# A change to a kernel

A Trainium2 kernel in Tile. Each change is traced through the code before it is run; then its result is given, and at the end why.

## The inputs

From the reference program:

~~~python
D_MODEL = 1024
BATCH = 1
SEQ = 1024
DEPTH = 1
RET_HEADS = 4
RET_QK_DIM = 128
RET_V_DIM = 256
RET_CHUNK = 128
RET_QK_W = RET_HEADS * RET_QK_DIM
RET_V_W = RET_HEADS * RET_V_DIM
NA_HEADS = 8
NA_HEAD_DIM = 64
NA_W = NA_HEADS * NA_HEAD_DIM
GRID_W = 64
NA_WIN_ROWS = 8
NA_WIN_COLS = 16
NA_Q_BLOCK_COLS = 16
NA_K_BLOCK_COLS = 32
NA_REL_ROWS = 2 * NA_WIN_ROWS - 1
NA_REL_COLS = 2 * NA_WIN_COLS - 1
D_FF = 2816
RMS_EPS = 1e-6
ROPE_BASE = 10000.0
NEG_INF = -1e30
MIX_SPLITS = (RET_QK_W, RET_QK_W, RET_V_W, RET_V_W, NA_W, NA_W, NA_W, D_MODEL, D_MODEL)
MIX_IN_W = sum(MIX_SPLITS)
kernel_name = "hybrid_retention_natten_macaron_block"
_drawn_inputs = setup_inputs
def setup_inputs(seed: int = 0) -> dict:
    key = jax.random.key(seed)
    ks = jax.random.split(key, 20)
    f32 = jnp.float32
    def w(k, shape, fan_in):
        return jax.random.normal(k, (DEPTH,) + shape, f32) * (fan_in ** -0.5)
    def gain(k):
        return 1.0 + 0.05 * jax.random.normal(k, (DEPTH, D_MODEL), f32)
    gamma0 = 1.0 - 2.0 ** (-5.0 - np.arange(RET_HEADS, dtype=np.float32))
    logit0 = jnp.asarray(np.log(gamma0 / (1.0 - gamma0)), f32)
    return {
        "x": jax.random.normal(ks[0], (BATCH, SEQ, D_MODEL), f32),
        "ffn1_pre_norm": gain(ks[1]),
        "ffn1_w_in": w(ks[2], (D_MODEL, 2 * D_FF), D_MODEL),
        "ffn1_w_out": w(ks[3], (D_FF, D_MODEL), D_FF),
        "ffn1_post_norm": gain(ks[4]),
        "mix_pre_norm": gain(ks[5]),
        "w_mix_in": w(ks[6], (D_MODEL, MIX_IN_W), D_MODEL),
        "ret_decay_fwd": logit0[None] + 0.1 * jax.random.normal(ks[7], (DEPTH, RET_HEADS), f32),
        "ret_decay_bwd": logit0[None] + 0.1 * jax.random.normal(ks[8], (DEPTH, RET_HEADS), f32),
        "na_rel_bias": 0.02 * jax.random.normal(ks[9], (DEPTH, NA_HEADS, NA_REL_ROWS, NA_REL_COLS), f32),
        "w_ret_out": w(ks[10], (RET_V_W, D_MODEL), RET_V_W),
        "w_na_out": w(ks[11], (NA_W, D_MODEL), NA_W),
        "w_mix_out": w(ks[12], (D_MODEL, D_MODEL), D_MODEL),
        "mix_post_norm": gain(ks[13]),
        "ffn2_pre_norm": gain(ks[14]),
        "ffn2_w_in": w(ks[15], (D_MODEL, 2 * D_FF), D_MODEL),
        "ffn2_w_out": w(ks[16], (D_FF, D_MODEL), D_FF),
        "ffn2_post_norm": gain(ks[17]),
    }
def setup_inputs(seed=0):
    import zlib
    import numpy as np
    out = dict(_drawn_inputs(seed))
    spreads = {}
    factors = {'na_rel_bias': 8.0, 'ffn2_post_norm': 3.635}
    for name, (base, spread) in spreads.items():
        noise = np.random.default_rng([zlib.crc32(name.encode()), seed]).standard_normal(out[name].shape)
        drawn = base * np.exp(spread * noise) if base else spread * noise
        out[name] = __import__('jax').numpy.asarray(drawn.astype(out[name].dtype))
    for name, factor in factors.items():
        out[name] = (out[name] * factor).astype(out[name].dtype)
    return out
~~~

## The kernel

This version passes the check below. Parts that the changes do not touch are left out, as marked.

~~~python
from contextlib import ExitStack
import numpy as np
import concourse.bass as bass
import concourse.tile as tile
from concourse import mybir
from concourse.masks import make_identity
from concourse._compat import with_exitstack
F32 = mybir.dt.float32
F32R = mybir.dt.float32r
AF = mybir.ActivationFunctionType
ALU = mybir.AluOpType
AX = mybir.AxisListType
PSUM = bass.MemoryType.PSUM
DRAM = bass.MemoryType.DRAM
P = 128
D = 1024
S = 1024
KT = D // P
TT = S // P
DFF = 2816
FT = DFF // P
EPS = 1e-6
RH = 4
NHP = 4
# ... lines 25 to 31 stand in the diff
class Core:
    def __init__(self, tc, const, wpool, psum, dram):
        self.tc, self.nc = tc, tc.nc
        self.const, self.wpool, self.psum, self.dram = const, wpool, psum, dram
        nc = self.nc
        self.ident = const.tile([P, P], F32, name="ident")
        make_identity(nc, self.ident)
        self.mhalf = const.tile([P, 8], F32, name="mhalf")
        nc.gpsimd.memset(self.mhalf, -0.5)
        self.small = None
    def split(self, h, l, src, scale=None, eng=None):
        nc = self.nc
        hf = h.bitcast(F32)
        if scale is None:
            nc.scalar.copy(h, src)
            (eng or nc.vector).tensor_tensor(l, src, hf, ALU.subtract)
        else:
            nc.scalar.activation(h, src, AF.Copy, scale=scale)
            nc.vector.scalar_tensor_tensor(l, src, scale, hf, op0=ALU.mult, op1=ALU.subtract)
    def store(self, dst, src):
        self.nc.gpsimd.dma_start(dst, src)
    def raw(self, src, n=D):
        raw = self.wpool.tile([P, D], F32, tag="wraw", name="wraw", bufs=3)
        self.nc.sync.dma_start(raw[:, :n], src)
        return raw
    def piece(self, src, eng=None):
        h = self.wpool.tile([P, 512], F32R, tag="wh", name="wh", bufs=8)
        l = self.wpool.tile([P, 512], F32R, tag="wl", name="wl", bufs=8)
        self.split(h, l, src, eng=eng)
        return h, l
# ... lines 62 to 72 stand in the diff
        r = self.small.tile([P, 8], F32, tag="rstd", name="rstd", bufs=4)
        self.nc.gpsimd.tensor_tensor(r[:, :n], ms, self.mhalf[:, :n], ALU.pow)
        return r
    def norm_T(self, x, gain, t, pool, put, ss=None):
        nc = self.nc
        xn = pool.tile([P, D], F32, tag="tmp", name="tmp", bufs=3)
        if ss is None:
# ... lines 80 to 83 left out
        with self.tc.high_priority(offset=100):
            nc.vector.tensor_scalar(ss[:, 2:3], ss[:, 0:1], ss[:, 1:2], EPS, ALU.add, ALU.add)
# ... lines 86 to 90 left out
    def flip(self, halves, t, put, tag="pt", bufs=2):
# ... lines 92 to 101 left out
    def out_proj(self, nk, lhs, wload, done, groups=((0, 1, 2), (3, 4, 5), (6, 7)), tail=3, lag=8, space=3):
# ... lines 103 to 113 left out
        for toks in groups:
            banks = {t: [self.bank() for _ in range(2)] for t in toks}
# ... lines 116 to 121 left out
            for t in toks:
                for k, a, w in last:
                    one(t, k, a, w)
                f = done(t, banks[t])
                if f is not None:
                    left.append([max(lag, max([e[0] for e in left], default=-space) + space), f])
        return [f for _, f in left]
class Filler:
    def __init__(self, gen):
        self.gen, self.marks = gen, set()
    def step(self):
        m = next(self.gen, "end")
        if m == "end":
            return False
# ... lines 136 to 142 stand in the diff
    def until(self, mark):
        while mark not in self.marks:
            assert self.step()
    def drain(self):
        while self.step():
            pass
class Ep:
    def __init__(self, c, pool, post, pre, half, resid, dst, put):
        self.c, self.pool, self.half, self.resid, self.dst, self.put = c, pool, half, resid, dst, put
        nc = c.nc
        self.post = pool.tile([P, D], F32, tag="gpost", name="gpost", bufs=1)
        nc.sync.dma_start(self.post, post)
        self.pre = None
        if pre is not None:
            self.pre = pool.tile([P, D], F32, tag="gpre", name="gpre", bufs=1)
            nc.sync.dma_start(self.pre, pre)
    def __call__(self, t, banks):
        c, nc = self.c, self.c.nc
        y = self.pool.tile([P, D], F32, tag="tmp", name="tmp", bufs=3)
        x = self.pool.tile([P, D], F32, tag="epx", name="epx", bufs=2)
        nc.sync.dma_start(x, self.resid(t))
        ss = c.small.tile([P, 3], F32, tag="ss3", name="ss3", bufs=6)
        f = 4.0 if self.half else 1.0
        for b in range(2):
            nc.scalar.activation(y[:, b * 512:(b + 1) * 512], banks[b], AF.Square,
                                 scale=(1.0 / 16.0 if self.half else 1.0 / 32.0), accum_out=ss[:, b:b + 1])
        nc.vector.tensor_scalar(ss[:, 2:3], ss[:, 0:1], ss[:, 1:2], f * EPS, ALU.add, ALU.add)
        r = c.rstd(ss[:, 2:3], 1)
        sx = c.small.tile([P, 3], F32, tag="ss3", name="ss3", bufs=6)
        for b in range(2):
            bs = slice(b * 512, (b + 1) * 512)
            nc.vector.scalar_tensor_tensor(y[:, bs], banks[b], r[:, 0:1], self.post[:, bs],
                                           op0=ALU.mult, op1=ALU.mult)
            (nc.gpsimd if t > 5 else nc.vector).tensor_tensor(x[:, bs], y[:, bs], x[:, bs], ALU.add)
            if self.pre is not None:
                nc.scalar.activation(y[:, bs], x[:, bs], AF.Square, scale=1.0 / 32.0, accum_out=sx[:, b:b + 1])
        (nc.sync.dma_start if self.pre is None else c.store)(self.dst(t), x)
        if self.pre is not None:
            return c.norm_T(x, self.pre, t, self.pool, self.put, sx)
class Winograd:
    NAMES = ("a11", "a12", "a22", "s1", "s2", "s3", "s4")
    def __init__(self, c, pools, tmp, bufs, spill=None):
        self.c, self.tmp, self.spill, self.s3_on_pool = c, tmp, spill, ()
        self.pools, self.bufs, self.ops = dict(zip(self.NAMES, (pools[i] for i in (0, 0, 1, 2, 2, 2, 2)))), bufs, {}
# ... lines 187 to 193 left out
    def put(self, t, g, pt):
# ... lines 195 to 203 left out
        if g == 0:
# ... lines 205 to 208 left out
            eng = nc.gpsimd if t in self.s3_on_pool else nc.vector
            eng.tensor_tensor(self.s3, h1, self.a21, ALU.subtract)
            eng.tensor_tensor(self.s3, self.s3, l1, ALU.add)
            return
        a21, s3 = self.a21, self.s3
        s1 = a21 if self.spill is None else tmp()
        c.split(*self.part("a22", ts), pt)
        nc.vector.tensor_tensor(s1, pt, a21, ALU.add)
        c.split(*self.part("s3", ts), s3)
        nc.vector.tensor_tensor(s3, pt, s3, ALU.subtract)
        c.split(*self.part("s1", ts), s1)
        c.split(*self.part("s2", ts), s3)
        nc.gpsimd.tensor_tensor(s3, h2, s3, ALU.subtract)
        nc.gpsimd.tensor_tensor(s3, s3, l2, ALU.add)
        return lambda: c.split(*self.part("s4", ts), s3, eng=nc.gpsimd)
def xslice(xop):
    def f(k, h):
        s = slice(h * 512, (h + 1) * 512)
# ... lines 227 to 242 stand in the diff
            g = self.c.raw(self.srcs[i][0])
            self.begun[i] = []
            for j, a in enumerate(("a11", "a12")):
                self.begun[i].append(self.c.bank())
                b = self.c.piece(g[:, j * 512:(j + 1) * 512])
                ah, al = self.x.op(a)
                for k in range(4):
                    self.c.mm3(self.begun[i][j], [p[:, k * P:(k + 1) * P] for p in b], (ah[:, k], al[:, k]),
                               k == 0, k == 3)
                    yield
    def lead(self, save=None, between=(), on_pool=()):
        n = self.held + self.saved
        for i in (*range(self.held, n), *range(self.held)):
            if i in self.begun:
                continue
            g = self.c.raw(self.srcs[i][0])
            eng = self.c.nc.gpsimd if i in on_pool else None
            ps = [self.product("a11", g[:, :512], eng), self.product("a12", g[:, 512:], eng)]
            if between:
                f = between.pop(0)()
                if f is not None:
                    between.append(f)
            if i >= self.held:
                sb = [save(), save()]
                for a, b in zip(sb, ps):
                    for p, s in self.pieces(a):
                        self.c.nc.scalar.copy(p, b[:, s])
                ps = sb
            self.begun[i] = ps
    @staticmethod
    def pieces(a):
        a = a if isinstance(a, list) else [a]
        n = 512 // len(a)
        return [(p, slice(j * n, (j + 1) * n)) for j, p in enumerate(a)]
    def behind(self, e):
# ... lines 278 to 284 stand in the diff
        b11, b21, b12, b22 = g[:, :512], g[:, 512:], u[:, :512], u[:, 512:]
        t1, t3, t4 = b11, b12, b21
        t2 = c.wpool.tile([P, 512], F32, tag="t2", name="t2", bufs=1)
        p1 = self.begun[i][0] if i in self.begun else self.product("a11", b11)
        c11 = out(0)
        for p, s in self.pieces(p1):
            nc.scalar.copy(c11[:, s], p)
        self.behind(tt(t1, b12, b11, ALU.subtract))
        tt(t2, b22, t1, ALU.subtract)
# ... lines 294 to 303 stand in the diff
        self.last = tt(c21, p7, c12, ALU.add).ins
        p5 = self.product("s1", t1)
        c22 = out(3)
        tt(c22, p5, c21, ALU.add)
        tt(c12, p5, c12, ALU.add)
        done(3)
        tt(t4, b21, t2, ALU.subtract)
        p4 = self.product("a22", t4)
        tt(c21, p4, c21, ALU.add)
        done(1)
        p3 = self.product("s4", b22)
        tt(c12, p3, c12, ALU.add)
        done(2)
def ffn_in(c, pairs, pool, put):
    nc = c.nc
    for i in range(FT):
# ... lines 320 to 332 stand in the diff
        self.c, self.tmp, self.dst = c, tmp, dst
    def __call__(self, i, gt):
        c, eng, j = self.c, self.c.nc.gpsimd, i // 2
        if i % 2 == 0:
            self.a11, self.a21 = gt[:, 512:], gt[:, :512]
            return
        a11, a21, a12, a22 = self.a11, self.a21, gt[:, 512:], gt[:, :512]
        s = [self.tmp.tile([P, 4, P], F32, tag="cmb", name="cmb", bufs=4).rearrange("p k t -> p (k t)")
             for _ in range(4)]
        for o, a, b, op in ((0, a21, a22, ALU.add), (2, a11, a21, ALU.subtract), (1, a22, s[2], ALU.subtract),
                            (3, a12, s[1], ALU.subtract)):
# ... lines 344 to 349 stand in the diff
    def __call__(self, src):
        p = self.pools[self.n % len(self.pools)]
        self.n += 1
        r = p.tile([P, 512], F32, tag="graw", name="graw", bufs=self.raws[p is not self.pools[0]])
        self.c.nc.sync.dma_start(r, src)
        a = [p.tile([P, 512], F32R, tag=g, name=g, bufs=self.pools.count(p)) for g in ("gh", "gl")]
        self.c.split(*a, r)
# ... lines 357 to 363 stand in the diff
        ss = [c.small.tile([P, 6], F32, tag="ss4", name="ss4", bufs=TT) for _ in range(TT)]
        self.ss = [(s[:, :3], s[:, 3:]) for s in ss]
    def gains(self):
        for g, src in zip((self.post, self.pre), self.src):
            if g is not None:
                self.c.nc.sync.dma_start(g, src)
    def square(self, t, b, h, junk, out=None, eng=None):
        c = self.c
        c.nc.scalar.activation(junk, h, AF.Square, scale=1.0 / 16.0, accum_out=self.ss[t][0][:, b:b + 1])
        (eng or c.nc.gpsimd).tensor_tensor(h if out is None else out, h, self.post[:, b * 512:(b + 1) * 512], ALU.mult)
    def steps(self, t, x, halves):
        c, nc = self.c, self.c.nc
        ss, sx = self.ss[t]
        nc.vector.tensor_scalar(ss[:, 2:3], ss[:, 0:1], ss[:, 1:2], 4.0 * EPS, ALU.add, ALU.add)
        r = c.rstd(ss[:, 2:3], 1)
        yield
        for b, h in enumerate(halves):
            bs = slice(b * 512, (b + 1) * 512)
            nc.vector.scalar_tensor_tensor(x[:, bs], h, r[:, 0:1], x[:, bs], op0=ALU.mult, op1=ALU.add)
            nc.sync.dma_start(self.dst(t)[:, bs], x[:, bs])
            if self.pre is not None:
                nc.scalar.activation(h, x[:, bs], AF.Square, scale=1.0 / 32.0, accum_out=sx[:, b:b + 1])
        yield
        if self.pre is None:
            return
        nc.vector.tensor_scalar(sx[:, 2:3], sx[:, 0:1], sx[:, 1:2], EPS, ALU.add, ALU.add)
        r = c.rstd(sx[:, 2:3], 1)
        for b, h in enumerate(halves):
# ... lines 392 to 432 stand in the diff
        tt(q[1][:, u], b, q[0][:, u], ALU.add)
    def p5(u, b):
        nc.scalar.copy(q[2][:, u], b)
    def p7(u, b):
        tt(q[3][:, u], b, q[1][:, u], ALU.add)
        def more():
            xload(u)
            add(q[1][:, u], q[1][:, u], q[2][:, u], ALU.add)
            add(q[2][:, u], q[3][:, u], q[2][:, u], ALU.add)
            ep.square(u, 1, q[2][:, u], spare[u])
        later.extend((more, None))
    def p4(u, b):
        tt(q[3][:, u], b, q[3][:, u], ALU.add)
        ep.square(u, 0, q[3][:, u], b)
        later.extend(stages(u, (q[3][:, u], q[2][:, u])))
    def stages(t, halves):
        g = ep.steps(t, xs[t], halves)
        f = []
        return [lambda: next(g), lambda: next(g)] + [
            lambda: f.append(next(g)), lambda: f[0](*(("ps", 6) if i < 6 else ("pt", 2)))] * (ep.pre is not None)
    def p2(u, b):
        tt(q[0][:, u], b, q[0][:, u], ALU.add)
        ep.square(4 + u, 0, q[0][:, u], b)
    def p3(u, b):
        e = tt(q[1][:, u], b, q[1][:, u], ALU.add)
        out = q[1][:, u] if ep.pre is not None else q[3][:, u]
        ep.square(4 + u, 1, q[1][:, u], b if ep.pre is not None else spare[2 + u % 2], out, nc.vector if u == 3 else nc.gpsimd)
        g = ep.steps(4 + u, xs[4 + u], (q[0][:, u], out))
        next(g)
        rest.append(g)
        if u > 0:
            with c.tc.issue_after(e.ins):
                next(rest[u - 1])
        if u == 3:
            next(g)
        if ep.pre is not None:
# ... lines 469 to 506 stand in the diff
            side[n]()
        if n in xloads:
            xload(xloads[n])
        if later and i > 3:
# ... lines 511 to 513 left out
        if k == 0:
            banks = {u: c.bank() if i % 2 == 0 or u < 2 else c.bank("pt", 2) for u in range(4)}
        ab = operands.pop(n)
        if i == len(products) - 1 and k >= NK - 4:
            last.append((k, *ab))
        else:
            for u in range(4):
                one(u, k, *ab)
        if k == NK - 1:
            operand(n + 2)
# ... lines 524 to 530 stand in the diff
    def lhs(k, toks):
        n = len(toks) * P
        p0 = toks[0] * P
        raw = pool.tile([P, 384], F32, tag="graw", name="graw", bufs=2)
        h = pool.tile([P, 384], F32R, tag="gh", name="gh", bufs=3)
        l = pool.tile([P, 384], F32R, tag="gl", name="gl", bufs=3)
        c.nc.sync.dma_start(raw[:, :n], src(k)[:, p0:p0 + n])
        c.split(h[:, :n], l[:, :n], raw[:, :n])
        return {t: (h[:, j * P:(j + 1) * P], l[:, j * P:(j + 1) * P]) for j, t in enumerate(toks)}
    return lhs
def na_cores(c, pool, d, bias, fill, n0, n1, n2, side={}):
    nc = c.nc
    kop, qraw, qop, vop, ots, bts = {}, {}, {}, {}, {}, {}
    def qload(hp):
        qraw[hp] = [pool.tile([P, S], F32, tag="qraw", name="qraw", bufs=2) for _ in range(2)]
# ... lines 546 to 554 left out
    def load(hp):
        kr = pool.tile([P, S], F32, tag="kraw", name="kraw", bufs=1)
        nc.sync.dma_start(kr, d["nk"][hp])
        kop[hp] = [pool.tile([P, S], F32R, tag=f"k{e}", name=f"k{e}", bufs=2) for e in range(2)]
        for e in range(2):
            es, es_ = slice(64 * e, 64 * e + 64), slice(64 - 64 * e, 128 - 64 * e)
            for b in range(2):
                bs = slice(b * 512, b * 512 + 512)
                c.split(kop[hp][e][es, bs], kop[hp][e][es_, bs], kr[es, bs], eng=nc.gpsimd if hp and b else None)
# ... lines 564 to 625 left out
    for i in range(n + 2):
# ... lines 627 to 640 left out
        if 1 <= i <= n:
            hp, _, _, cb = units[i - 1]
# ... lines 643 to 645 left out
        if i >= 2:
            hp, _, rg, cb = units[i - 2]
# ... lines 648 to 651 left out
class Decays:
    def __init__(self, c, pool, logits, tabs):
        nc = c.nc
        t = pool.tile([P, 8, 6], F32, name="dect")
        x = pool.tile([P, 8], F32, name="decx")
        nc.sync.dma_start(x, logits)
        a, e, z, w, s, lg = (t[:, :, i] for i in range(6))
        nc.vector.tensor_scalar(a, x, -1.0, None, ALU.mult)
        nc.vector.tensor_tensor(a, a, x, ALU.min)
        nc.scalar.activation(e, a, AF.Exp)
        nc.vector.tensor_scalar(w, e, 2.0, None, ALU.add)
        nc.vector.reciprocal(w, w)
        nc.vector.tensor_tensor(z, e, w, ALU.mult)
        nc.vector.tensor_tensor(w, z, z, ALU.mult)
        nc.vector.memset(s, 1.0 / 17.0)
        for n in (15, 13, 11, 9, 7, 5, 3, 1):
            nc.vector.tensor_tensor(s, s, w, ALU.mult)
            nc.vector.tensor_scalar(s, s, 1.0 / n, None, ALU.add)
        nc.vector.tensor_tensor(s, s, z, ALU.mult)
        nc.vector.tensor_scalar(lg, x, 0.0, None, ALU.min)
        nc.vector.scalar_tensor_tensor(lg, s, -2.0, lg, op0=ALU.mult, op1=ALU.add)
        self.lg = lg
        tb = pool.tile([P, 4], F32, name="dectb")
        nc.sync.dma_start(tb, tabs[:, 256:260])
        df = pool.tile([P, 2, P], F32, name="decd")
        nc.sync.dma_start(df.rearrange("p a b -> p (a b)"), tabs[:, :256])
        self.qd = pool.tile([P, 2, RH], F32, name="decq")
        self.kd = pool.tile([P, 2, RH], F32, name="deck")
        self.gc = pool.tile([P, 2, RH], F32, name="decg")
        self.dm = pool.tile([P, RH, P], F32, name="decm")
        for b in range(2):
            ls = lg[:, 4 * b:4 * b + 4]
            nc.vector.tensor_scalar(self.qd[:, b], ls, tb[:, b:b + 1], None, ALU.mult)
            nc.vector.tensor_scalar(self.kd[:, b], ls, tb[:, 2 + b:3 + b], None, ALU.mult)
            nc.vector.tensor_scalar(self.gc[:, b], ls, 128.0, None, ALU.mult)
        for h in range(RH):
            nc.vector.tensor_scalar(self.dm[:, h], df[:, 0], lg[:, h:h + 1], None, ALU.mult)
            nc.vector.scalar_tensor_tensor(self.dm[:, h], df[:, 1], lg[:, 4 + h:5 + h], self.dm[:, h],
                                           op0=ALU.mult, op1=ALU.add)
        for q in (self.qd, self.kd, self.gc, self.dm):
            nc.scalar.activation(q, q, AF.Exp)
        for q in (self.kd, self.dm):
            nc.vector.tensor_scalar(q, q, RET_SCALE, None, ALU.mult)
# ... lines 695 to 699 left out
def ret_cores(c, pool, spool, d, dec, fill, n):
    nc = c.nc
    NC = TT
    def load(h):
        raw = {}
        for q in "kq":
            raw[q] = pool.tile([P, S], F32, tag=f"{q}raw", name=f"{q}raw", bufs=1)
            nc.sync.dma_start(raw[q], d[f"r{q}"][h])
        return raw
# ... lines 709 to 736 left out
    def update(h, b, kd, cc, v, old, new):
        up = c.bank()[:, :256]
# ... lines 739 to 772 left out
    def store(h, cc, yn):
        cs = slice(cc * P, (cc + 1) * P)
        rg = spool.tile([P, 2, P], F32, tag="rg", name="rg", bufs=2)
        nc.sync.dma_start(rg, d["rg"][2 * h:2 * h + 2, :, cs].rearrange("k p t -> p k t"))
        pt = c.bank("pt", 2)
        for j in range(2):
            nc.tensor.transpose(pt[:, j * P:(j + 1) * P], yn[:, j * P:(j + 1) * P], c.ident)
        nc.vector.tensor_tensor(rg, pt[:, :256].rearrange("p (k t) -> p k t", k=2), rg, ALU.mult)
        c.store(d["ry"][2 * h:2 * h + 2, :, cs].rearrange("k p t -> p k t"), rg)
    left = []
    raw = load(0)
# ... lines 784 to 786 left out
    for h in range(RH):
# ... lines 788 to 801 left out
        raw = load(h + 1) if h + 1 < RH else None
# ... lines 803 to 835 left out
    for e in left:
        fill(n[8])
        store(*e)
@with_exitstack
def trunk_layer(ctx: ExitStack, tc, x, g1a, w1i, w1o, g1b, gma, wmt, wnv, wrv, logits, dtab, rope, bias,
                wro, wno, wmo, gmb, g2a, w2i, w2o, g2b, out):
    nc = tc.nc
    const = ctx.enter_context(tc.tile_pool(name="const", bufs=1))
    wpool = ctx.enter_context(tc.tile_pool(name="w", bufs=1))
    psum = ctx.enter_context(tc.tile_pool(name="psum", bufs=1, space=PSUM))
    dram = ctx.enter_context(tc.tile_pool(name="dram", bufs=1, space=DRAM))
    edge = ctx.enter_context(tc.tile_pool(name="edge", bufs=1, side="right"))
    c = Core(tc, const, wpool, psum, dram)
    c.small = const
    edge.tile([P, 120], F32, name="edge")
    const.tile([P, 8], F32, name="pad")
# ... lines 852 to 857 stand in the diff
        "nq": dt("nq", [NHP, P, S]), "nk": dt("nk", [NHP, P, S]), "nv": dt("nv", [16, 64, 512]), "nvg": dt("nvg", [4, 4, P, 512]),
        "no": dt("no", [NHP, P, S]), "rq": dt("rq", [RH, P, S]), "rk": dt("rk", [RH, P, S]),
        "rv": dt("rv", [TT, P, D]), "rg": dt("rg", [8, P, S]), "ry": dt("ry", [8, P, S]),
        "sr": dt("sr", [8, P, S]), "sn": dt("sn", [8, P, S]), "z": dt("z", [8, P, S]), "m": dt("m", [8, P, S]),
# ... lines 862 to 865 left out
    def pool(stack, name, side="left"):
        return stack.enter_context(tc.tile_pool(name=name, bufs=1, side=side))
# ... lines 868 to 870 left out
    with tc.tile_pool(name="norm1", bufs=1) as ep:
        g = ep.tile([P, D], F32, tag="gpre", name="gpre", bufs=1)
        nc.sync.dma_start(g, g1a)
        for t in range(TT):
            xt = ep.tile([P, D], F32, tag="epx", name="epx", bufs=3)
            nc.sync.dma_start(xt, x[t * P:(t + 1) * P, :])
            f = c.norm_T(xt, g, t, ep, wx.put)()
            if f is not None:
                f()
        fin = Pairs(c, wx, [(w1i[i], w1i[FT + i]) for i in LeftFactors.order], 3, 3)
# ... lines 881 to 886 stand in the diff
    x0pool = pool(right, "x0", "right")
    x1_stack = ExitStack()
    x1pool = pool(x1_stack, "x1", "right")
    wx = Winograd(c, (x0pool, x1pool, spool), None, (4, 4, 2, 8, 8, 8, 8), d["a21"])
# ... lines 891 to 902 stand in the diff
    a21 = []
    def xh(t, k):
        return a21 if (t, k) == (1, 0) else wx.op(("a11", "a12", None, "a22")[2 * t + k])
    def vproj(src, groups, done):
        for toks in groups:
            banks = {t: c.bank() for t in toks}
            for k in range(KT):
                if k % 2 == 0:
                    w = ahead.pop(k // 2) if k // 2 in ahead else c.load_w(src[k // 2])
                for t in toks:
                    tt = slice((t % 4) * P, (t % 4 + 1) * P)
                    c.mm3(banks[t], [q[:, k % 4, tt] for q in xh(t // 4, k // 4)], w[k % 2], k == 0, k == KT - 1)
                    yield
            for t in toks:
                done(t, banks[t])
# ... lines 918 to 925 left out
        def f(t, b):
            e = ev()
            nc.scalar.copy(e[:, :512], b)
            c.store(d["rv"][t][:, j * 512:(j + 1) * 512], e[:, :512])
# ... lines 930 to 936 left out
    def first():
# ... lines 938 to 949 left out
    with tc.tile_pool(name="pa", bufs=1) as pa:
        evpool[:] = [pa]
        fill.drain()
# ... lines 953 to 959 left out
        for i, (_, _, f, g, fn) in enumerate(jobs):
# ... lines 961 to 964 left out
            def done(j):
                h = j % 2
                if fn == "rotary":
                    rotate(turners[j], half(), parts[j], *tabs[h])
                elif fn is not None:
                    nc.scalar.activation(parts[j], parts[j], fn)
                c.store((f, g)[j // 2][:, h * 512:(h + 1) * 512], parts[j])
            mx.run(i, part, done)
            if i == 2:
                x1pool = pool(x1_stack, "x1b", "right")
                a21[:] = [x1pool.tile([P, 4, 512], F32R, name=f"a21{q}") for q in "hl"]
                for k in range(2):
                    raw = c.raw(d["a21"][:, 2 * k:2 * k + 2].rearrange("p k t -> p (k t)"))
# ... lines 978 to 989 left out
    def gate(i, dst, halves=(0, 1)):
# ... lines 991 to 1002 left out
    def products():
# ... lines 1004 to 1015 left out
        for i in range(4, 8):
            raw = c.raw(d["no"][i - 4])
# ... lines 1018 to 1034 left out
    with tc.tile_pool(name="na", bufs=1) as na:
# ... lines 1036 to 1038 left out
    with tc.tile_pool(name="ret", bufs=1) as ret:
# ... lines 1040 to 1044 left out
    fill.drain()
# ... lines 1046 to 1050 left out
    for k in range(KT):
        raw = c.raw(d["ry"][k])
        c.split(yop[0][k // 4][:, k % 4], yop[1][k // 4][:, k % 4], raw)
    for i0 in (0, 3, 6):
        tiles = range(i0, min(i0 + 3, 8))
        m, z, w, banks = {}, {}, {}, {}
# ... lines 1057 to 1069 left out
        for i in tiles:
            for k in range(KT if i0 > 0 else 0):
                one(i, k)
            for h in range(2):
                hs = slice(h * 512, (h + 1) * 512)
                nc.vector.tensor_tensor(m[i][:, hs], banks[i][h], m[i][:, hs], ALU.mult)
                nc.vector.tensor_tensor(m[i][:, hs], m[i][:, hs], z[i][:, hs], ALU.add)
            c.store(d["m"][i], m[i])
# ... lines 1078 to 1084 left out
    with tc.tile_pool(name="ep2", bufs=1) as ep:
        rest = c.out_proj(KT, stream(c, gs, lambda k: d["m"][k]), lambda k: c.load_w(wmo[k]),
                          Ep(c, ep, gmb, g2a, False, rows(x1), rows(x2), wx.put))
        fin = Pairs(c, wx, [(w2i[i], w2i[FT + i]) for i in LeftFactors.order], 3, 1)
        def save():
            return [gs.tile([P, 384], F32, tag=n, name=n, bufs=3)[:, :256] for n in ("gh", "gl")]
        fin.lead(save, rest)
# ... lines 1092 to 1107 stand in the diff
    f = np.float32
    i = np.arange(P)
    dtab = np.zeros((P, 260), f)
    dtab[:, :P] = np.maximum(i[None, :] - i[:, None], 0)
    dtab[:, P:256] = np.maximum(i[:, None] - i[None, :], 0)
    dtab[:, 256], dtab[:, 257], dtab[:, 258], dtab[:, 259] = i + 1, P - i, P - 1 - i, i
    inv = (f(1.0) / (f(10000.0) ** np.linspace(0.0, 1.0, 64, dtype=f))).astype(f)
    ang = (np.arange(S, dtype=f)[:, None] * inv[None, :]).astype(f).T
    cos, sin = np.cos(ang).astype(f), np.sin(ang).astype(f)
    rope = np.stack([np.concatenate([cos, cos]), np.concatenate([sin, -sin])], axis=1)
    return dtab, np.ascontiguousarray(rope)
def _bias_tiles(rel):
    out = np.empty((4, 6, P, 2, 384), np.float32)
    q = np.arange(P)
    k = np.arange(384)
    for rg in range(2):
        for v, cb in enumerate((0, 1, 3)):
            qr, qc = (8 * rg + q // 16)[:, None], (16 * cb + q % 16)[:, None]
            kr, kc = (4 * rg + k // 32)[None], (KEY_OFF[cb] + k % 32)[None]
            rs, ws = np.clip(qr - 4, 0, 8), np.clip(qc - 8, 0, 48)
            ok = (kr >= rs) & (kr < rs + 8) & (kc >= ws) & (kc < ws + 16)
            ri, ci = np.clip(kr - qr + 7, 0, 14), np.clip(kc - qc + 15, 0, 30)
            t = np.where(ok[None], rel[:, ri, ci], np.float32(-1e30))
            out[:, rg * 3 + v] = t.reshape(4, 2, P, 384).transpose(0, 2, 1, 3)
    return out
def _tiles_T(w, k):
# ... lines 1134 to 1140 stand in the diff
    a = {n: np.asarray(v)[0] for n, v in inputs.items()}
    def gain(n):
        return np.ascontiguousarray(np.broadcast_to(a[n][None], (P, D)))
    wm = a["w_mix_in"]
    wt = np.concatenate([wm[:, 0:1024], wm[:, 2048:4096], wm[:, 4608:6656]], axis=1)
    dtab, rope = _consts()
    logits = np.concatenate([a["ret_decay_fwd"], a["ret_decay_bwd"]])
    wno = _tiles_T(a["w_na_out"], 4).reshape(4, 2, P, 512).transpose(0, 2, 1, 3).reshape(4, P, D)
    arrays = [
        a["x"], gain("ffn1_pre_norm"), _tiles_T(a["ffn1_w_in"], KT), _quads(a["ffn1_w_out"]),
        gain("ffn1_post_norm"), gain("mix_pre_norm"), _tiles_T(wt, KT),
        wm[:, 4096:4608].reshape(4, 2, P, 512).transpose(0, 2, 1, 3).reshape(4, P, D),
        wm[:, 1024:2048].reshape(4, 2, P, 2, 512).transpose(3, 0, 2, 1, 4).reshape(2, 4, P, D), np.broadcast_to(logits[None], (P, 8)), dtab, rope,
        _bias_tiles(a["na_rel_bias"]), _tiles_T(a["w_ret_out"], KT), wno, a["w_mix_out"].reshape(KT, P, D),
# ... lines 1155 to 1161 stand in the diff
        feeds[f"in_{i}_dram"] = v
        args.append(nc.dram_tensor(f"in_{i}_dram", v.shape, mybir.dt.from_np(v.dtype), kind="ExternalInput").ap())
    args.append(nc.dram_tensor("out_0_dram", (S, D), F32, kind="ExternalOutput").ap())
    with tile.TileContext(nc) as tc:
        trunk_layer(tc, *args)
    r = _run(nc, [feeds], core_ids=[0])
    return r.results[0]["out_0_dram"].reshape(1, S, D)
~~~

## The check

Each version is built for the chip and then run in the instruction-level simulator with its race detector on. The run must end, and the outputs must be finite and agree with the reference within bounds. A version can fail by a data race, a semaphore race, a deadlock, NaN or inf, wrong values, a read of memory that it has not written, or a refusal by the build. The simulator fills memory that was never written with NaN and refuses most reads of bytes that still belong to an earlier tile. Tile gives a tile its slot at its first write; tiles of one tag take their slots in the order in which the code first writes them, while other ready work may be reordered; a deadlock over slots is found when the kernel is built.

## Change 1, to the kernel above

~~~diff
--- before.py
+++ after.py
@@ -25,7 +25,6 @@
 NA_FILL = (12, 2, 2)
 RET_FILL = (14, 2, 2, 4, 2, 3, 0, 1, 2)
 FLIP_FILL = (8, 8, 8, 8, 2)
-LOADS = (0, 2, 4, 6, 9, 12, 14, 17, 20, 23, 26, 29)
 NA_UNITS = ((0, 0, 0), (3, 1, 0), (1, 0, 1), (1, 0, 2), (4, 1, 1), (4, 1, 2), (2, 0, 3), (5, 1, 3))
 KEY_OFF = (0, 8, 24, 32)
 RET_SCALE = 128 ** -0.5
@@ -62,11 +61,11 @@
     def load_w(self, src):
         raw = self.raw(src)
         return [self.piece(raw[:, b * 512:(b + 1) * 512]) for b in range(2)]
-    def mm3(self, ps, a, b, start, stop):
+    def mm3(self, ps, a, b, start, stop, more=False):
         mm = self.nc.tensor.matmul
-        mm(ps, a[0], b[0], start=start, stop=False)
-        mm(ps, a[0], b[1], start=False, stop=False)
-        mm(ps, a[1], b[0], start=False, stop=stop)
+        mm(ps, a[0], b[0], start=start, stop=False, skip_group_check=more)
+        mm(ps, a[0], b[1], start=False, stop=False, skip_group_check=more)
+        mm(ps, a[1], b[0], start=False, stop=stop, skip_group_check=more)
     def bank(self, tag="ps", bufs=6):
         return self.psum.tile([P, 512], F32, tag=tag, name=tag, bufs=bufs)
     def rstd(self, ms, n):
@@ -136,7 +135,7 @@
         if m is not None:
             self.marks.add(m)
         return True
-    def __call__(self, n):
+    def __call__(self, n=1):
         for _ in range(n):
             if not self.step():
                 return
@@ -227,16 +226,19 @@
         return xop[0][k // 4][:, k % 4, s], xop[1][k // 4][:, k % 4, s]
     return f
 class Pairs:
-    def __init__(self, c, x, srcs, held, saved=0):
-        self.c, self.x, self.srcs, self.held, self.saved = c, x, srcs, held, saved
+    def __init__(self, c, x, srcs, held, saved=0, side=None):
+        self.c, self.x, self.srcs, self.held, self.saved, self.side = c, x, srcs, held, saved, side
         self.begun = {}
         self.last = None
-    def product(self, a, b, eng=None):
-        bank = self.c.bank()
+    def product(self, a, b, eng=None, onto=None):
+        bank = self.c.bank() if onto is None else onto
         ah, al = self.x.op(a)
         b = self.c.piece(b, eng)
         for k in range(4):
-            self.c.mm3(bank, [p[:, k * P:(k + 1) * P] for p in b], (ah[:, k], al[:, k]), k == 0, k == 3)
+            self.c.mm3(bank, [p[:, k * P:(k + 1) * P] for p in b], (ah[:, k], al[:, k]),
+                       onto is None and k == 0, k == 3, onto is not None)
+        if self.side is not None:
+            self.side()
         return bank
     def leads(self):
         for i in range(self.held):
@@ -278,7 +280,7 @@
         if self.last is not None:
             self.c.tc.add_manual_dep(e.ins, self.last.name, mybir.DependencyInfo(
                 mybir.DependencyClass.NoSync, mybir.DependencyReason.DATA), reason="order")
-    def run(self, i, out, done):
+    def run(self, i, out, done, chain=False):
         c, nc = self.c, self.c.nc
         tt = nc.vector.tensor_tensor
         g, u = (c.raw(a) for a in self.srcs[i])
@@ -294,10 +296,13 @@
         p6 = self.product("s2", t2)
         c12 = out(2)
         tt(c12, p6, c11, ALU.add)
-        p2 = self.begun[i][1] if i in self.begun else self.product("a12", b21)
-        for p, s in self.pieces(p2):
-            tt(c11[:, s], p, c11[:, s], ALU.add)
-        done(0)
+        if chain and i not in self.begun:
+            done(0, self.product("a12", b21, onto=p1))
+        else:
+            p2 = self.begun[i][1] if i in self.begun else self.product("a12", b21)
+            for p, s in self.pieces(p2):
+                tt(c11[:, s], p, c11[:, s], ALU.add)
+            done(0)
         self.behind(tt(t3, b22, b12, ALU.subtract))
         p7 = self.product("s3", t3)
         c21 = out(1)
@@ -320,13 +325,15 @@
         gate = [pool.tile([P, 512], F32, tag=f"c{j}", name=f"c{j}", bufs=2) for j in range(2)]
         gt = pool.tile([P, S], F32, tag="gt", name="gt", bufs=3)
         up = gt[:, :512], gt[:, 512:]
-        def done(j):
+        def done(j, src=None):
             if j < 2:
-                nc.scalar.activation(gate[j], gate[j], AF.Silu)
+                nc.scalar.activation(gate[j], gate[j] if src is None else src, AF.Silu)
             if j in (1, 2):
                 nc.vector.tensor_tensor(up[j % 2], gate[j % 2], up[j % 2], ALU.mult)
-        pairs.run(i, (*gate, *up).__getitem__, done)
+        pairs.run(i, (*gate, *up).__getitem__, done, True)
         put(i, gt)
+    pairs.side.drain()
+    pairs.side = None
 class LeftFactors:
     order = [j + h * FT // 2 for j in range(FT // 2) for h in range(2)]
     def __init__(self, c, tmp, dst):
@@ -344,6 +351,33 @@
             eng.tensor_tensor(s[o], a, b, op)
         for n, a in zip(Winograd.NAMES, (a11, a12, a22, *s)):
             c.store(self.dst[n][:, j * 512:(j + 1) * 512], a)
+def right_factors(c, pool, w_out, dst, first):
+    nc = c.nc
+    tt = nc.vector.tensor_tensor
+    for _ in range(first):
+        yield
+    for k in range(FT // 2):
+        g, u = (pool.tile([P, D], F32, tag="wq", name="wq", bufs=2) for _ in range(2))
+        t2 = pool.tile([P, 512], F32, tag="wt", name="wt", bufs=1)
+        nc.sync.dma_start(g, w_out[k, 0])
+        nc.sync.dma_start(u, w_out[k, 1])
+        b11, b21, b12, b22 = g[:, :512], g[:, 512:], u[:, :512], u[:, 512:]
+        yield
+        yield
+        yield
+        tt(b11, b12, b11, ALU.subtract)
+        c.store(dst["s1"][:, k * 512:(k + 1) * 512], b11)
+        yield
+        tt(t2, b22, b11, ALU.subtract)
+        c.store(dst["s2"][:, k * 512:(k + 1) * 512], t2)
+        yield
+        tt(b12, b22, b12, ALU.subtract)
+        c.store(dst["s3"][:, k * 512:(k + 1) * 512], b12)
+        yield
+        tt(b21, b21, t2, ALU.subtract)
+        c.store(dst["a22"][:, k * 512:(k + 1) * 512], b21)
+        yield
+        yield
 class Blocks:
     def __init__(self, c, pools, raws):
         self.c, self.pools, self.raws, self.n = c, pools, raws, 0
@@ -357,7 +391,7 @@
         return a
 class Epilogue:
     def __init__(self, c, pool, post, pre, resid, dst, put):
-        self.c, self.resid, self.dst, self.put = c, resid, dst, put
+        self.c, self.pool, self.resid, self.dst, self.put = c, pool, resid, dst, put
         self.src = post, pre
         self.post, self.pre = (None if g is None else pool.tile([P, D], F32, name=f"gain{i}")
                                for i, g in enumerate(self.src))
@@ -392,41 +426,18 @@
             bs = slice(b * 512, (b + 1) * 512)
             nc.vector.scalar_tensor_tensor(h, x[:, bs], r[:, 0:1], self.pre[:, bs], op0=ALU.mult, op1=ALU.mult)
         yield lambda *a: c.flip(halves, t, self.put, *a)
-def ffn_out(c, tiles, q, blocks, w_out, gl, ep, side={}):
+def ffn_out(c, xtiles, spare, q, blocks, w_out, fac, gl, ep, side={}):
     nc = c.nc
     NK = FT // 2
     tt, add = nc.vector.tensor_tensor, nc.gpsimd.tensor_tensor
-    spare = [t[2][:, 3] for b in tiles for t in b]
     later, rest, flips, xs = [], [], [], {}
-    def quad(k, i, j):
-        return tiles[i][j][k // 4][:, k % 4]
-    def load(i, j, n):
-        m = min(4, NK - 4 * n)
-        nc.sync.dma_start(tiles[i][j][n][:, :m], w_out[2 * i + j][:, n * 2048:n * 2048 + m * 512]
-                          .rearrange("p (k f) -> p k f", k=m))
     def xload(t):
-        if t < 4 or ep.pre is None:
-            tile = (tiles[0][1] + tiles[0][0])[t // 2]
-            xs[t] = tile[:, t % 2 * 2:t % 2 * 2 + 2].rearrange("p k f -> p (k f)")
-            nc.sync.dma_start(xs[t], ep.resid(t))
+        if t // 2 < len(xtiles):
+            xs[t] = xtiles[t // 2][:, t % 2 * 2:t % 2 * 2 + 2].rearrange("p k f -> p (k f)")
         else:
-            xs[t] = c.raw(ep.resid(t))
-    order = []
-    def sub(out, a, b):
-        e = nc.gpsimd.tensor_tensor(out, a, b, ALU.subtract).ins
-        if order:
-            c.tc.add_manual_dep(e, order[-1].name, mybir.DependencyInfo(
-                mybir.DependencyClass.NoSync, mybir.DependencyReason.DATA), reason="order")
-        order.append(e)
-    def t1(k):
-        sub(quad(k, 0, 0), quad(k, 0, 1), quad(k, 0, 0))
-    def t2(k):
-        sub(spare[k % 4], quad(k, 1, 1), quad(k, 0, 0))
-    def t3(k):
-        sub(quad(k, 0, 1), quad(k, 1, 1), quad(k, 0, 1))
-    def t4(k):
-        t2(k)
-        sub(quad(k, 0, 0), quad(k, 1, 0), spare[k % 4])
+            p, n = (ep.pool, "xr") if t < 7 else (c.wpool, "wraw")
+            xs[t] = p.tile([P, D], F32, tag=n, name=n, bufs=3)
+        nc.sync.dma_start(xs[t], ep.resid(t))
     def p1(u, b):
         nc.scalar.copy(q[0][:, u], b)
     def p6(u, b):
@@ -469,38 +480,33 @@
             flips.extend(next(rest[j]) for j in ((), (), (0,), (1, 2, 3))[u])
         if u == 2 and 7 not in xs:
             xload(7)
-    def b11(k):
-        if k < 4:
-            if k % 2 == 0:
-                raws.append(c.raw(w_out[0][:, k * 512:(k + 2) * 512]))
-            return raws[-1][:, k % 2 * 512:k % 2 * 512 + 512]
-        return quad(k, 0, 0)
-    raws = []
-    products = (("a11", b11, p1), ("s1", lambda k: quad(k, 0, 0), p5),
-                ("s2", lambda k: spare[k % 4], p6), ("s3", lambda k: quad(k, 0, 1), p7),
-                ("a22", lambda k: quad(k, 0, 0), p4), ("a12", lambda k: quad(k, 1, 0), p2),
-                ("s4", lambda k: quad(k, 1, 1), p3))
+    raws, quads = {}, {"a11": (0, 0), "a12": (1, 0), "s4": (1, 1)}
+    def raw(n, k):
+        if k % 2 == 0:
+            m = min(2, NK - k)
+            raws[n] = c.wpool.tile([P, D], F32, tag="wraw", name="wraw", bufs=3)
+            if n in quads:
+                i, j = quads[n]
+                nc.sync.dma_start(raws[n][:, :m * 512].rearrange("p (k f) -> p k f", k=m),
+                                  w_out[k:k + m, j, :, i * 512:(i + 1) * 512].rearrange("k p f -> p k f"))
+            else:
+                nc.sync.dma_start(raws[n][:, :m * 512], fac[n][:, k * 512:(k + m) * 512])
+        return c.piece(raws[n][:, k % 2 * 512:k % 2 * 512 + 512])
+    products = (("a11", p1), ("s1", p5), ("s2", p6), ("s3", p7), ("a22", p4), ("a12", p2), ("s4", p3))
     steps = [(i, k) for i in range(len(products)) for k in range(NK)]
-    loads = dict(zip(LOADS, ((0, 0, 1), (0, 0, 2), (0, 0, 0),
-                             *((i, j, n) for i, j in ((0, 1), (1, 1), (1, 0)) for n in range(3)))))
     xloads = {n: 4 + j for j, n in enumerate((68, 69, 70) if ep.pre is not None else (59, 62, 65, 68))}
     operands, banks, last = {}, {}, []
-    def prepare(n):
-        for f, n0 in zip((t1, t2, t3, t4), (8, 19, 24, 30)):
-            if 0 <= n - n0 < NK:
-                f(n - n0)
     def operand(n):
         if n < len(steps) and n not in operands:
             i, k = steps[n]
-            operands[n] = blocks(gl[products[i][0]][:, k * 512:(k + 1) * 512]), c.piece(products[i][1](k))
+            name = products[i][0]
+            g = blocks(gl[name][:, k * 512:(k + 1) * 512])
+            operands[n] = g, raw(name, k)
     def one(u, k, a, b):
         c.mm3(banks[u], [p[:, u * P:(u + 1) * P] for p in a], b, k == 0, k == NK - 1)
     for n, (i, k) in enumerate(steps):
         for m in range(2):
             operand(n + m)
-        if n in loads:
-            load(*loads[n])
-        prepare(n)
         if n == NK:
             ep.gains()
         if n in side:
@@ -524,7 +530,7 @@
             for u in range(4):
                 for e in last:
                     one(u, *e)
-                products[i][2](u, banks[u])
+                products[i][1](u, banks[u])
     assert not later
     return flips
 def stream(c, pool, src):
@@ -852,6 +858,7 @@
     def dt(name, shape):
         return dram.tile(shape, F32, name=name)
     gl = [{n: dt(f"g{i}{n}", [P, FT // 2 * 512]) for n in Winograd.NAMES} for i in range(2)]
+    wf = [{n: dt(f"w{i}{n}", [P, FT // 2 * 512]) for n in ("s1", "s2", "s3", "a22")} for i in range(2)]
     x1, x2 = dt("x1", [S, D]), dt("x2", [S, D])
     d = {
         "a21": dt("a21", [P, 4, 512]),
@@ -881,6 +888,7 @@
         fin.lead(lambda: early.tile([P, 512], F32, tag="lead", name="lead", bufs=6), on_pool=(3, 4, 5, 0))
     g0 = pool(left, "gl10")
     with tc.tile_pool(name="fin1", bufs=1) as fp:
+        fin.side = Filler(right_factors(c, fp, w1o, wf[0], 21))
         ffn_in(c, fin, fp, LeftFactors(c, early, gl[0]))
     right.close()
     spool = pool(left, "s1")
@@ -891,12 +899,12 @@
     ep_stack, g_stack = ExitStack(), ExitStack()
     ep = pool(ep_stack, "ep1")
     g1 = pool(g_stack, "gl11")
-    b11, b12, b21, b22 = ([p.tile([P, 4, 512], F32, tag="x", name="x", bufs=n) for p, n in q] for q in (
-        ((x0pool, 4),) * 3, ((x1pool, 2), (x1pool, 2), (x0pool, 4)), ((spool, 8),) * 3, ((spool, 8),) * 3))
+    xt = [x1pool.tile([P, 4, 512], F32, tag="x", name="x", bufs=2) for _ in range(2)]
+    junk = spool.tile([P, 4, 512], F32, tag="x", name="junk", bufs=8)
     q = [p.tile([P, 4, 512], F32, tag="x", name="q", bufs=n) for p, n in ((ep, 2), (ep, 2), (spool, 8), (spool, 8))]
     ahead = {}
     fo = Epilogue(c, ep, g1b, gma, rows(x), rows(x1), wx.put)
-    rest = ffn_out(c, [[b11, b12], [b21, b22]], q, Blocks(c, (g0, g1, g1, g1), (1, 3)), w1o, gl[0], fo,
+    rest = ffn_out(c, xt, [junk[:, i] for i in range(4)], q, Blocks(c, (g0, g1, g1, g1), (1, 3)), w1o, wf[0], gl[0], fo,
                    {n: (lambda j=j: ahead.update({j: c.load_w(wnv[j])})) for j, n in enumerate((65, 66))})
     g_stack.close()
     wx.tmp = pool(g_stack, "cmb1")
@@ -1092,16 +1100,17 @@
         for f in rest:
             f()
     with tc.tile_pool(name="fin2", bufs=1) as fp:
+        fin.side = Filler(right_factors(c, fp, w2o, wf[1], 21))
         ffn_in(c, fin, fp, LeftFactors(c, cmb, gl[1]))
     left.close()
     a_stack.close()
     g_stack.close()
     g0, g1, w2 = (pool(right, n, "right") for n in ("gl20", "gl21", "w2"))
-    tiles = [[[w2.tile([P, 4, 512], F32, tag="x", name="x", bufs=12) for _ in range(3)] for _ in range(2)]
-             for _ in range(2)]
+    xt = [w2.tile([P, 4, 512], F32, tag="x", name="x", bufs=5) for _ in range(4)]
+    junk = w2.tile([P, 4, 512], F32, tag="x", name="junk", bufs=5)
     with tc.tile_pool(name="out2", bufs=1) as op:
         q = [op.tile([P, 4, 512], F32, tag="q", name="q", bufs=4) for _ in range(4)]
-        ffn_out(c, tiles, q, Blocks(c, (g0, g1, g0, g1), (2, 2)), w2o, gl[1],
+        ffn_out(c, xt, [junk[:, i] for i in range(4)], q, Blocks(c, (g0, g1, g0, g1), (2, 2)), w2o, wf[1], gl[1],
                 Epilogue(c, op, g2b, None, rows(x2), rows(out), None))
     right.close()
 def _consts():
@@ -1134,7 +1143,7 @@
     return np.ascontiguousarray(w.reshape(k, P, -1, P).transpose(2, 1, 0, 3).reshape(-1, P, k * P))
 def _quads(w):
     k, f = w.shape
-    return np.ascontiguousarray(w.reshape(2, k // 256, P, 2, f // 2).transpose(0, 3, 2, 1, 4).reshape(4, P, -1))
+    return w.reshape(2, k // 256, P, 2, f // 2).transpose(1, 3, 2, 0, 4).reshape(k // 256, 2, P, -1)
 def kernel(**inputs):
     import concourse.bacc as _bacc
     from concourse.bass_utils import run_bass_kernel_spmd as _run
@@ -1155,7 +1164,7 @@
         gain("mix_post_norm"), gain("ffn2_pre_norm"), _tiles_T(a["ffn2_w_in"], KT),
         _quads(a["ffn2_w_out"]), gain("ffn2_post_norm"),
     ]
-    nc = _bacc.Bacc("TRN2", target_bir_lowering=False, num_devices=1)
+    nc = _bacc.Bacc("TRN2", target_bir_lowering=False, num_devices=1, dynamic_dma_scratch_size=4096)
     feeds, args = {}, []
     for i, v in enumerate(arrays):
         v = np.ascontiguousarray(v)
~~~

### Trace

**Step 1. The hunks in order.**
- `LOADS` is dropped.
- `mm3` gains `more`, passed as `skip_group_check`.
- `Filler.__call__` gets the default n=1.
- `Pairs` gains `side`; `product` gains `onto` and one `side()` call per product.
- `run` gains `chain`, which puts a12's product onto p1's bank (tag ps, 6 bufs).
- `ffn_in`: `done(j, src)`, `chain=True`, then a drain of `side`.
- `right_factors` is new: tags wq (2 × 4 KiB) and wt (2 KiB), with stores to `dst`.
- `Epilogue` keeps `pool`.
- `ffn_out`: resident quadrants go; operands come by `raw` from `w_out` or `fac` through wraw (3 bufs); residuals use `xtiles`, xr (3) or wraw; `spare` is passed in.
- `trunk_layer`: DRAM tiles `wf`, smaller sets of x tiles, `fin.side`, new arguments.
- `_quads` has a new layout. The DMA scratch becomes 4096.

**Step 2. Chained bank.** For i=6, the first pair not led in fin1, `p1 = self.product("a11", b11)` starts at k=0 and ends at k=3. `nc.scalar.copy(c11[:, s], p)` then reads it. p6 takes another bank. Then `onto=p1` runs 12 matmuls with start False.

Does the second group add or overwrite? The PSUM page of the Trainium skill says that a matmul without `first_mm` adds where the bit is set, that `last_mm` has no observable effect, and that a ScalarE read changes no bit. No other matmul enters that bank, because the tile is live. All 512 columns of the bank were set by p1, so the sum is p1+p2 everywhere. The copy must finish before the accumulation; this is a read then a write of one tile, which Tile orders, and two engines on one bank are serialized.

Is plain p1 still needed? `tt(c12, p6, c11, ALU.add)` reads the SBUF copy, and the Silu that overwrites `gate[0]` is emitted after it. Later terms use c12 and c21 only. `done(2)` multiplies `up[0]` by `gate[0]`, which holds Silu(p1+p2). At most p1 and p6 are held beside the next bank, against six. For led pairs the old branch runs, and `mx.run` has `chain` False, so its one-argument `done(j)` is called as before. This closes.

**Step 3. Count of side steps.** In fin1, 6 led pairs call 5 products and 16 call 7: 30+112=142 calls. The generator yields 21 times, then 11 × 8 = 88, or 109 in all. In fin2, 4×5+18×7=146. A call past the end returns from `step()` as False. The drain would also finish any rest. All four factors for k=0..10 are therefore written before `ffn_out` is emitted.

**Step 4. Factor algebra and layout.** `_quads` reshapes (2816,1024) to (2, 11, 128, 2, 512) = (i, k, p, j, f), and the transpose gives (k, j, p, i, f). So `w_out[k,0]` is [b11 | b21] and `w_out[k,1]` is [b12 | b22], which matches `b11, b21, b12, b22 = g[:, :512], g[:, 512:], u[:, :512], u[:, 512:]`.

For every k: b11 becomes b12−b11 and goes to s1. t2 = b22−s1 goes to s2. b12 becomes b22−b12 and goes to s3, after its old value was used by s1. b21 becomes b21−t2 and goes to a22. The removed code gave t1 = quad(0,1)−quad(0,0), t2 = quad(1,1)−t1, t3 = quad(1,1)−quad(0,1), t4 = quad(1,0)−t2, the same four.

For direct reads, `quads` gives a11→(0,0), a12→(1,0), s4→(1,1) as (i, j), and the slice `w_out[k:k+m, j, :, i*512:...]` picks b11, b21 and b22. The old products used these same quadrants.

**Step 5. Slots of the generator.** k=0 writes g and u into the two wq slots. k=1's g must wait until one of them is free: the old g's after the s1 and a22 stores of k=0, the old u's after the s3 store. Can that wait be circular? Those stores wait only for subtractions, and these only for k=0's loads, all emitted earlier. wt has one slot; t2 of k=1 waits for the s2 store and the `b21` subtraction of k=0, also earlier. No cycle follows. The in-place subtractions overlap their inputs exactly, element on element. `behind` only puts a main-line op after an older `last`.

**Step 6. `raw` in `ffn_out`.** k=0: m=2, a [P,2,512] view for both sides. k=1 reuses `raws[n]` at columns 512:1024. k=4: columns 2048:3072 of `fac`. k=10: m=1, columns 5120:5632, exactly the width 11·512, and only `[:, :512]` is read. No unwritten half is touched. Each name is loaded at its own k=0 before its k=1, since operands are prepared in ascending n. The `fac` reads follow stores to the same DRAM tiles `wf[0]` or `wf[1]`, which Tile tracks. A DMA reading what another wrote needs the first one's completion semaphore by the skill's DMA page; Tile puts it in.

**Step 7. Residuals, first call.** `xtiles` has 2 tiles, so t=0..3 use x1pool. t=4,5,6 (n=68,69,70) fill the 3 xr slots. t=7 takes wraw at u==2 of `p3`, when all 77 operand loads are emitted. Does a later `load_w` stall for ever on that slot? Two slots remain, which later loads can take. Formerly xs[4..7] all went through the same tag, so this is not tighter. The loads at n=65,66 are consumed at once by `piece`.

**Step 8. Shared x slots, first call.** x1pool has 2 slots; the wx operand a22 needs both. Is it written before xt is done? The reads of xs[0..3] are all in `later`, and `assert not later` shows it emptied before the return. The flips of tokens 4..7 are returned in `flips`, and the operand names in `xh` tie a22 to that half. spool holds q[2], q[3] and junk, 3 of 8, all last used in products 1..4 or their stages; the eight s operands come after. In this call `p3` squares into the bank, not into `spare`. The spare slices are `[P, 512]`, as before, and are written before anything could read them; nothing does. Lines of `Winograd.put` are left out, but its parts s1..s4 are in the g≠0 branch, after a21 exists.

**Step 9. Second call.** w2 has 5 slots for 4 xt and junk. `t // 2 < 4` holds for every t, so `ep.pool` is not used. x loads at 59, 62, 65, 68 land in tiles 2 and 3, apart from tokens 0..3 in tiles 0 and 1.

**Step 10. Space.** The full total has unseen tiles, but the difference can be formed. fin1 and fin2 grow by 8192+2048 = 10240 bytes per partition. ep1 grows by 3·4096 = 12288. The others keep or shrink: w2 falls from 12 to 5 tiles of 8192. The scratch falls from 16384 to 4096, which frees 12288. Every pool set that fitted before still fits, ep1 with no margin lost.

**Step 11. Smaller descriptor scratch.** The hang page of the skill names too many descriptors for the Pool queue's carveout as a hang. The new stores are [128, 512] rows: 128 runs, 8 per engine plus a completion. The ry store has 128·2 = 256 runs, or 16 plus one. At 16 bytes a descriptor that is 272 bytes per engine and side. Single DMAs are small against 4096 bytes per partition over 16 partitions per ring. The skill does not say how several outstanding DMAs share a shortened ring; this stays a small residual doubt.

**Step 12. Leftover names.** `products[i][1]` matches the two-element tuples, and `products[i][0]` is still the name. The printed lines use no `prepare`, `tiles` or `order` of the old form. All operands of the new DVE ops are fp32 SBUF from partition 0, and Silu reads PSUM on ScalarE, which is legal.

**Step 13. Weighing.** No step found a fault. The riskiest new access is the accumulation onto p1's bank after its group ended and was read; the bits stay set, its matmuls pass `skip_group_check`, and the tile stays live until the Silu. The shortened scratch is next, and the printed transfers are small for it. The forecast is that the version passes.

Verdict before the run: it passes the check (chance of passing: 84 in 100).

### Result

The version passed the check. It also gave the right result on a Trainium2 chip.

## Why change 1 passed

A near version deadlocked:

~~~text
DeadlockException: Deadlock detected!
Tile wraw_5778 (needed by I-5779, InstDMACopy from kernel.py::489) is waiting for a slot of tag 'wraw' (without tag= or offset=, a tile's tag is its name) of pool 'w' (bufs=3); all of that tag's slots are held by wraw_5683, wraw_5715, wraw_5744.
Tile gh_5842 (needed by I-5844, InstTensorCopy from kernel.py::45) is waiting for a slot of tag 'gh' (without tag= or offset=, a tile's tag is its name) of pool 'gl10' (bufs=1); all of that tag's slots are held by gh_5774.
[cut]
~~~

From that version to this one:

~~~diff
--- before.py
+++ after.py
@@ -392,5 +392,5 @@
 class Epilogue:
     def __init__(self, c, pool, post, pre, resid, dst, put):
-        self.c, self.resid, self.dst, self.put = c, resid, dst, put
+        self.c, self.pool, self.resid, self.dst, self.put = c, pool, resid, dst, put
         self.src = post, pre
         self.post, self.pre = (None if g is None else pool.tile([P, D], F32, name=f"gain{i}")
@@ -436,5 +436,6 @@
             xs[t] = xtiles[t // 2][:, t % 2 * 2:t % 2 * 2 + 2].rearrange("p k f -> p (k f)")
         else:
-            xs[t] = c.wpool.tile([P, D], F32, tag="wraw", name="wraw", bufs=3)
+            p, n = (ep.pool, "xr") if t < 7 else (c.wpool, "wraw")
+            xs[t] = p.tile([P, D], F32, tag=n, name=n, bufs=3)
         nc.sync.dma_start(xs[t], ep.resid(t))
     def p1(u, b):
~~~

In the first `ffn_out` call every product draws its right operand through `wraw`, which has three slots. The `s4` product starts at step 66, and `raw` takes a slot at each even k. `xload` puts residuals 4, 5 and 6 at steps 68, 69 and 70, and their readers are the `ep.steps` that only `p3` starts, at the end of step 76.

In the near version all three residuals took `wraw`. At step 71, `operand(72)` asks for the k=6 tile. `p3` needs that operand, and the three slots wait for `p3`: a cycle. The message shows `wraw_5778` waiting while `wraw_5683`, `wraw_5715` and `wraw_5744` hold all slots. These are likely xs[4], xs[5] and xs[6], since the message does not name them. The `gh_5842` wait is likely a consequence.

The line `p, n = (ep.pool, "xr") if t < 7 else (c.wpool, "wraw")` moves the three to their own slots. Residual 7 may use `wraw`, because it loads at u == 2 of `p3`, when every operand tile has been requested. The kernel before the change put all four residuals through `c.raw`, but its `s4` operands came from resident quadrants, so no `s4` operand from step 68 on had to wait for a `wraw` slot.

The rule follows from the code and the message: a slot is freed only after its tile's last access, so tiles whose last accesses depend on a later tile of the tag that is still waiting for a slot must never hold all of its slots.

The trace in hindsight. The forecast was right. Step 7 decided it: residuals 4 to 6 "fill the 3 xr slots", and t=7 takes `wraw` "when all 77 operand loads are emitted". That is the true protection. It did not say why the three must stay off `wraw` while `s4` still loads; it asked only about a later `load_w`. 

Recounted: 142, 146 and 109 side steps, 10240 and 12288 bytes. Step 8 leaned on left-out lines of `Winograd.put`. Step 11's doubt over the shorter descriptor scratch is settled for this kernel by the chip run, as is step 2's accumulation onto p1's bank.

To carry over. When operands that were resident start to stream through a small tag, list every long-lived tile of that tag, and check that those whose last access needs an operand loaded later through the same tag leave at least one slot free.
